# A change to a kernel

A Trainium2 kernel in Tile. Each change is traced through the code before it is run; then its result is given, and at the end why.

## The inputs

From the reference program:

~~~python
D_MODEL = 1024
BATCH = 1
SEQ = 1024
DEPTH = 2
DEC_BATCH = 1
DEC_SEQ = 512
PAST_LEN = 128
N_EVEN = (DEPTH + 1) // 2
N_ODD = DEPTH // 2
BLOCK = 128
ROPE_THETA = 10000.0
EPS = 1e-6
HEAD_DIM = 64
CONV_CH = D_MODEL // 2
CONV_WIDTH = 31
SWA_HEADS = (D_MODEL // 2) // HEAD_DIM
SWA_KV_HEADS = 2
WINDOW = 128
DIFF_HEADS = (D_MODEL // 2) // (2 * HEAD_DIM)
DIFF_WIDTH = DIFF_HEADS * 2 * HEAD_DIM
SSM_INNER = D_MODEL // 2
SSM_HEAD_DIM = 64
SSM_HEADS = SSM_INNER // SSM_HEAD_DIM
SSM_GROUPS = 2
SSM_STATE = 128
SSM_CONV = 5
SSM_CHUNK = 128
SSM_CONV_DIM = SSM_INNER + 2 * SSM_GROUPS * SSM_STATE
EVEN_SPLITS = (2 * CONV_CH, CONV_CH, SWA_HEADS * HEAD_DIM, SWA_KV_HEADS * HEAD_DIM,
               SWA_KV_HEADS * HEAD_DIM, SWA_HEADS * HEAD_DIM)
ODD_SPLITS = (DIFF_WIDTH, DIFF_WIDTH, DIFF_WIDTH, DIFF_WIDTH,
              SSM_INNER, SSM_CONV_DIM, SSM_HEADS, SSM_HEADS)
IN_EVEN = sum(EVEN_SPLITS)
IN_ODD = sum(ODD_SPLITS)
F32 = jnp.float32
~~~

The reference program's inputs, by name, type and shape:

~~~text
x_prompt: float32 [1, 1024, 1024]
x_sample: float32 [1, 512, 1024]
norm_g: float32 [2, 1024]
w_in0: float32 [1, 1024, 2816]
conv_w: float32 [1, 31, 512]
conv_b: float32 [1, 512]
conv_ln_g: float32 [1, 512]
conv_ln_b: float32 [1, 512]
sink: float32 [1, 8]
w_out0: float32 [1, 1024, 1024]
w_in1: float32 [1, 1024, 3600]
lambda_q1: float32 [1, 64]
lambda_k1: float32 [1, 64]
lambda_q2: float32 [1, 64]
lambda_k2: float32 [1, 64]
diff_norm_g: float32 [1, 128]
ssm_conv_w: float32 [1, 5, 1024]
ssm_conv_b: float32 [1, 1024]
dt_bias_f: float32 [1, 8]
dt_bias_b: float32 [1, 8]
a_log_f: float32 [1, 8]
a_log_b: float32 [1, 8]
d_skip: float32 [1, 8]
ssm_norm_g: float32 [1, 512]
w_out1: float32 [1, 1024, 1024]
final_norm_g: float32 [1024]
~~~

## The kernel

This version passes the check below. Parts that the changes do not touch are left out, as marked.

~~~python
import math
from contextlib import ExitStack, nullcontext
import numpy as np
import concourse.bass as bass
import concourse.tile as tile
from concourse import mybir
from concourse._compat import with_exitstack
F32 = mybir.dt.float32
F32R = mybir.dt.float32r
AF = mybir.ActivationFunctionType
ALU = mybir.AluOpType
AX = mybir.AxisListType
PSUM = bass.MemoryType.PSUM
DRAM = bass.MemoryType.DRAM
P = 128
DM = 1024
KT = DM // P
CH = 512
EPS = 1e-6
BIG = -1e30
LAM_INIT = 0.8 - 0.6 * math.exp(-0.3 * 1)
PC_G0, PC_G1, PC_GF, PC_CB, PC_LG, PC_LB = 0, 8, 16, 24, 28, 32
PC_CW = 36
PC_SB = PC_CW + 124
PC_SW = PC_SB + 8
PC_DG = PC_SW + 40
PC_SG = PC_DG + 1
PC_DTB = PC_SG + 4
PC_AL = PC_DTB + 1
NPRM = PC_AL + 1
RW_SINK, RW_DS, RW_LAM = 0, 8, 16
NROW = 16 + 256
PHASES = {
    "A1": (dict(cs=2, a=2, xs=1, fir=3, y6=5), dict(pjx=4, msx=1)),
    "A2": (dict(raw=2, v2=1, k4=3, v4=1, ct=4, ss=1, m2=1, sq=1, pT=5, pr=10, q6=2), dict(pjx=1, s1=3, trx=1)),
    "B1a": (dict(ct=10, ss=1, sq=1, dt=3, m2=3, a=3, y6=2), dict(pjx=4, msx=1)),
    "B1z": (dict(zr=2, zw=8, vw=8), dict(pjx=5)),
    "B1b": (dict(rk=2, lk=4, cs=2, p4=4, x3=2, bc=2, xd=2, y=2, t=1, nx=4, pb=1, yc=2, zt=1), dict(sg=1, msx=2, trx=1)),
    "B2": (dict(k4=4, v2=2, v4=2, q6=2, raw=2, pr=4, m2=2, sq=1, pT=3, ss=1, ct=2), dict(s1=2, trx=1)),
    "O1": (dict(sq=4, ct=16, ss=1, fin=16), dict(pjx=5)),
}
SHARED = dict(wr=3, e2=4, bcs=1)
BANKS = dict(pj=1, tr=1, ms=1)
@with_exitstack
def trunk_kernel(ctx, tc, x_p, x_s, xt_p, xt_s, w0, w1, wz, wdt, wo0, wo1, prm_d, row_d, cos_d, sin_d, cst_d, dlt_d, y_p, y_s):
    nc = tc.nc
    V, S, G, T_ = nc.vector, nc.scalar, nc.gpsimd, nc.tensor
    dma = nc.sync.dma_start
    def pool(name, bufs, **kw):
        return ctx.enter_context(tc.tile_pool(name=name, bufs=bufs, **kw))
# ... lines 51 to 57 left out
    def nm(s):
        cnt[0] += 1
        return f"{s}_{cnt[0]}"
    ph = {}
    def phase(name):
        if "stack" in ph:
            ph["stack"].close()
        st = ExitStack()
        if name is not None:
            ph["sb"], ph["ps"] = PHASES[name]
            kw = {} if not ph.get("on") else {"reuse_waits": "tile"}
            ph["on"] = True
            ph["sbp"] = {t: st.enter_context(tc.tile_pool(name=f"s{name}_{t}", bufs=1, **kw)) for t in ph["sb"]}
            ph["psp"] = {t: st.enter_context(tc.tile_pool(name=f"p{name}_{t}", bufs=1, space=PSUM, **kw))
                         for t in ph["ps"]}
        ph["stack"] = st
    def sb(tag, shape, dt=F32):
        if tag in SHARED:
            return wp.tile(list(shape), dt, tag=tag, name=nm(tag), bufs=SHARED[tag])
        return ph["sbp"][tag].tile(list(shape), dt, tag=tag, name=nm(tag), bufs=ph["sb"][tag])
    def pm(tag, shape=(P, CH)):
        extra = ph["ps"].get(tag + "x", 0)
        if extra:
            n = ph[tag] = (ph.get(tag, -1) + 1) % (BANKS[tag] + extra)
            if n >= BANKS[tag]:
                tag += "x"
        if tag in BANKS:
            return pp.tile(list(shape), F32, tag=tag, name=nm(tag), bufs=BANKS[tag])
        return ph["psp"][tag].tile(list(shape), F32, tag=tag, name=nm(tag), bufs=ph["ps"][tag])
    def x16():
        return xp.tile([P, KT, CH], F32R, tag="x16", name=nm("x16"))
    def tiny(n, tag, bufs=3):
        return tp.tile([P, n], F32, tag=tag, name=nm(tag), bufs=bufs)
    def const(shape, name, src=None, dt=F32):
        t = cp.tile(list(shape), dt, tag=name, name=name)
        if src is not None:
            dma(out=t, in_=src)
        return t
    def dram(shape, name, dt=F32):
        return dp.tile(list(shape), dt, tag=name, name=name)
    PAIR = (P, 2, CH)
    QUAD = (P, 4, P)
    HEADS = (P, 8, 64)
    prm = const([P, NPRM], "prm")
    cst = const([P, 5, P], "cst")
    ident = cst[:, 0, :]
    m_le, m_gt, m_ge, m_lt = (cst[:, i, :] for i in (1, 2, 3, 4))
    ones = const([P, P], "ones")
    V.memset(ones, 1.0)
    mean_w = const([P, P], "mean_w")
    V.memset(mean_w, 1.0 / 512)
    mhalf = const([P, 12], "mhalf")
    V.memset(mhalf, -0.5)
    SQ = [(x_p, y_p, 0, 2), (x_s, y_s, 2, 1)]
    XT = [xt_p, xt_s]
    CHUNKS = [(0, 0), (0, 1), (1, 0)]
    def xin(g):
        s, c = CHUNKS[g]
        return SQ[s][0].rearrange("(k p) t -> p k t", p=P)[:, :, c * CH:(c + 1) * CH]
    def yout(g):
        s, c = CHUNKS[g]
        return SQ[s][1].rearrange("(k p) t -> p k t", p=P)[:, :, c * CH:(c + 1) * CH]
    def pos(g):
        c = CHUNKS[g][1]
        return slice(c * CH, (c + 1) * CH)
    def tok(g):
        return slice(g * CH, (g + 1) * CH)
    TT = 3 * CH
    NBT = TT // P
    R = NBT * 8
    x1d = dram([P, KT, TT], "x1d")
    x2d = dram([P, KT, TT], "x2d")
    catd = [dram([P, KT, TT], f"cat{i}d") for i in range(2)]
    qd = [dram([4, P, TT], f"q{i}d") for i in range(2)]
    kd = [dram([1 if i == 0 else 4, P, TT], f"k{i}d") for i in range(2)]
    vd = [dram([1 if i == 0 else 4, P, NBT, P], f"v{i}d") for i in range(2)]
    gd = [dram([P, 4, TT], f"g{i}d") for i in range(3)]
    xbd = dram([P, NBT, 768], "xbd")
    bcd = dram([P, 4, TT], "bcd")
# ... lines 137 to 140 left out
    def rstd_of(ssq, n, scale, eps=None):
        v = tiny(12, "v")
        if eps is None:
            V.tensor_scalar(out=v[:, 0:n], in0=ssq, scalar1=scale, scalar2=EPS, op0=ALU.mult, op1=ALU.add)
        else:
            V.scalar_tensor_tensor(out=v[:, 0:n], in0=ssq, scalar=scale, in1=eps, op0=ALU.mult, op1=ALU.add)
        r = tiny(12, "r")
        G.tensor_tensor(out=r[:, 0:n], in0=v[:, 0:n], in1=mhalf[:, 0:n], op=ALU.pow)
        return r
    def tok_sum(slabs, n=4, tag="ms"):
        acc = pm(tag, (P, 12))[:, 0:n]
        for t in range(n):
            for i, sl in enumerate(slabs):
                T_.matmul(acc[:, t:t + 1], sl[:, t * P:(t + 1) * P], ones[:, 0:1],
                          start=(i == 0), stop=(i == len(slabs) - 1))
        return acc
    def tok_bcast(r, n=4, copy=True):
        bc = pm("ms", (P, n * P))
        for t in range(n):
            ph["last"] = T_.matmul(bc[:, t * P:(t + 1) * P], r[:, t:t + 1].to_broadcast([P, P]), ident,
                                   start=True, stop=True)
        if not copy:
            return bc
        o = sb("bcs", (P, n * P))
        S.activation(out=o, in_=bc, func=AF.Copy)
        return o
    def split_into(x, xh, xl, eng, g=None):
        if g is None:
            S.activation(out=xh, in_=x, func=AF.Copy)
            eng.tensor_tensor(out=xl, in0=x, in1=xh.bitcast(F32), op=ALU.subtract)
        else:
            S.activation(out=xh, in_=x, func=AF.Copy, scale=g)
            V.scalar_tensor_tensor(out=xl, in0=x, scalar=g, in1=xh.bitcast(F32), op0=ALU.mult, op1=ALU.subtract)
    def scaled(x, gcol, k, bc, n=2):
        for i in range(n):
            V.scalar_tensor_tensor(out=x[:, i, :], in0=x[:, i, :], scalar=prm[:, gcol + k + i:gcol + k + i + 1],
                                   in1=bc, op0=ALU.mult, op1=ALU.mult)
    def wide(tag="y6"):
        return sb(tag, (P, 3, CH)) if tag == "y6" else sb("a", (P, 3, CH + 30))[:, :, 0:CH]
    def tok_load(g):
        sq, c = CHUNKS[g]
        if g:
            slot = xp.tile([P, 4, DM], F32, tag="x16", name=nm("x16"))
# ... lines 184 to 192 left out
    def tok_ssq(xt):
        ssq = tiny(12, "ssq")[:, 0:4]
        for t in range(4):
            S.activation(out=xt[t], in_=xt[t], func=AF.Square, accum_out=ssq[:, t:t + 1])
        return ssq
    def x_load(g, ks):
        x, n = [], 3
        for k in range(ks.start, ks.stop, n):
            m = min(n, ks.stop - k)
            t = wide("a" if g == 1 and k == 6 else "y6")[:, 0:m, :]
            dma(out=t, in_=xin(g)[:, k:k + m, :])
            x += [(t, k, m)]
        return x
    def norm_first(x, ssq, copy=True):
        bc = tok_bcast(rstd_of(ssq, 4, 1.0 / DM), 4, copy)
        gate_ins.append(ph["last"])
        xh, xl = x16(), x16()
        for t, k, n in x:
            for i in range(n):
                scaled(t[:, i:i + 1, :], PC_G0, k + i, bc, 1)
                split_into(t[:, i, :], xh[:, k + i, :], xl[:, k + i, :], G if (k + i) // 3 == 1 else V)
        return xh, xl
    gate_ins = []
    HK = KT // 2
    def load_w(src, n=P, order=(0, 1), early=False):
        r = {}
        for i in order:
            if early:
                raw = sb("xs", (P, HK, P))
                wh, wl = (sb("fir", (P, HK, P), F32R) for _ in range(2))
            else:
                raw = sb("wr", (P, HK, P))[:, :, 0:n]
                wh, wl = (wp.tile([P, HK, P], F32R, tag=tg, name=nm(tg))[:, :, 0:n] for tg in ("wh", "wl"))
            dma(out=raw, in_=src[:, HK * i:HK * i + HK, :])
            S.activation(out=wh, in_=raw, func=AF.Copy)
            G.tensor_tensor(out=wl, in0=raw, in1=wh.bitcast(F32), op=ALU.subtract)
            r[i] = (wh, wl)
        return r
    def proj(w, x, m=P, ks=tuple(range(KT)), after=None, k0=0):
        xh, xl = x
        acc = pm("pj")[0:m, 0:xh.shape[2]]
        if after is None:
            after, held = ph.get("hold"), ks[0:1]
        else:
            held = [k for k in ks if k >= k0]
        for k in ks:
            wh, wl = w[k // HK]
            kk = k % HK
            with nullcontext() if after is None or k not in held else tc.issue_after(after.ins):
                T_.matmul(acc, wh[:, kk, :], xh[:, k, :], start=(k == ks[0]), stop=False)
                T_.matmul(acc, wh[:, kk, :], xl[:, k, :], start=False, stop=False)
                T_.matmul(acc, wl[:, kk, :], xh[:, k, :], start=False, stop=(k == ks[-1]))
        return acc
    phase("A1")
    s = [tok_ssq(tok_load(0))]
    dma(out=prm, in_=prm_d)
    x = [x_load(0, range(0, 3))]
    dma(out=cst, in_=cst_d[:, 0:5, :])
    wg = load_w(w0[1], order=(0,))
    x[0] += x_load(0, range(3, 8))
    wg.update(load_w(w0[1], order=(1,)))
    wv = load_w(w0[0], order=(0,))
    wv.update(load_w(w0[0], order=(1,), early=True))
    xt = [tok_load(1)]
    x += [x_load(1, range(8))]
    xt += [tok_load(2)]
    s += [tok_ssq(xt[0])]
    xn = [norm_first(x[0], s[0], False), norm_first(x[1], s[1])]
    s += [tok_ssq(xt[1])]
    xn += [norm_first(x_load(2, range(8)), s[2])]
    w_first = wg, wv
    rows = const([P, 16], "rows", row_d[0, 0:16].partition_broadcast(P))
    cs_ = {}
    def load_cs():
        for n, src in (("cos", cos_d), ("sin", sin_d)):
            cs_[n] = sb("cs", (P, 1024))
            dma(out=cs_[n], in_=src)
    cr = const([P, 4, P], "cr", dt=F32R)
    ngt = sb("fir", (P, 3, P))
    dma(out=ngt, in_=cst_d[:, 5:8, :])
    V.tensor_copy(out=cr[:, 0, :], in_=ident)
    V.tensor_copy(out=cr[:, 1:4, :], in_=ngt)
    ident_r, neg_lo, neg_hi = cr[:, 0, :], cr[:, 1, :], cr[:, 3, :]
    cwh = const([P, 4, 32], "cwh")
    V.memset(cwh, 0.0)
    V.tensor_scalar(out=cwh[:, :, 0:31], in0=prm[:, PC_CW:PC_CW + 124].rearrange("p (j t) -> p j t", j=4), scalar1=0.5,
                    scalar2=None, op0=ALU.mult)
    cws = const([P, 4, 16], "cws")
    V.tensor_tensor(out=cws, in0=cwh[:, :, 0::2], in1=cwh[:, :, 1::2], op=ALU.add)
    cb2 = const([P, 4], "cb2")
    V.tensor_scalar(out=cb2, in0=prm[:, PC_CB:PC_CB + 4], scalar1=2.0, scalar2=None, op0=ALU.mult)
    dgs = const([P, 1], "dgs")
    V.tensor_scalar(out=dgs, in0=prm[:, PC_DG:PC_DG + 1], scalar1=1.0 - LAM_INIT, scalar2=None, op0=ALU.mult)
    nsink = const([P, 8], "nsink")
    V.tensor_scalar(out=nsink, in0=rows[:, RW_SINK:RW_SINK + 8], scalar1=-1.0, scalar2=None, op0=ALU.mult)
    acoef = const([40, 1], "acoef")
    S.activation(out=acoef, in_=prm[0:40, PC_AL:PC_AL + 1], func=AF.Exp)
    V.tensor_scalar(out=acoef, in0=acoef, scalar1=-1.0, scalar2=None, op0=ALU.mult)
    lt0 = sb("fir", (P, 2, 2, 64))
    dma(out=lt0.rearrange("p a b d -> p (a b d)"), in_=row_d[0, RW_LAM:RW_LAM + 256].partition_broadcast(P))
    lpr = sb("fir", (P, 2, 64))
    V.tensor_tensor(out=lpr, in0=lt0[:, :, 0, :], in1=lt0[:, :, 1, :], op=ALU.mult)
    ls = const([P, 2], "ls")
    V.tensor_reduce(out=ls, in_=lpr, axis=AX.X, op=ALU.add)
    S.activation(out=ls, in_=ls, func=AF.Exp)
    nlam = const([P, 1], "nlam")
    V.tensor_tensor(out=nlam, in0=ls[:, 1:2], in1=ls[:, 0:1], op=ALU.subtract)
    V.tensor_scalar(out=nlam, in0=nlam, scalar1=-LAM_INIT, scalar2=None, op0=ALU.add)
    rk, lk, cyc = [], [], {"n": -1}
    def load_rk():
        t = sb("p4", (P, 768))[0:35]
        dma(out=t, in_=dlt_d)
        for i in range(4):
            if i < 2:
                r = sb("rk", (35, 8, P), F32R)
                for h in range(2):
                    V.tensor_copy(out=r[:, 4 * h:4 * h + 4, :], in_=t[:, 0:512].rearrange("p (a b) -> p a b", a=4))
                rk.append(r)
            l = sb("lk", (35, 2, P), F32R)
            V.tensor_copy(out=l, in_=t[:, 512:768].rearrange("p (a b) -> p a b", a=2))
            lk.append(l)
    def gate(acc, dst):
        t = sb("e2", (P, CH))
        S.activation(out=t, in_=acc, func=AF.Silu)
        dma(out=dst, in_=t)
    def gate2(acc, dst):
        t = sb("e2", (P, CH))
        S.activation(out=t, in_=acc, func=AF.Tanh, scale=0.5)
        V.scalar_tensor_tensor(out=t, in0=t, scalar=1.0, in1=acc, op0=ALU.add, op1=ALU.mult)
        dma(out=dst, in_=t)
    def rope(acc, scale, g, dst):
        cs = pos(g)
        r, rs = sb("e2", (P, CH)), sb("e2", (P, CH))
        S.activation(out=r, in_=acc, func=AF.Copy, scale=scale)
        for b in range(4):
            o = b ^ 1
            dma(out=rs[32 * b:32 * b + 32, :], in_=r[32 * o:32 * o + 32, :])
        V.tensor_tensor(out=r, in0=r, in1=cs_["cos"][:, cs], op=ALU.mult)
        G.tensor_tensor(out=rs, in0=rs, in1=cs_["sin"][:, cs], op=ALU.mult)
        V.tensor_tensor(out=r, in0=r, in1=rs, op=ALU.add)
        dma(out=dst[:, tok(g)], in_=r)
    def to_tok(src, n=4):
        pt = pm("tr", (P, n, P))
        for t in range(n):
            T_.transpose(pt[:, t, :], src[:, t * P:(t + 1) * P], ident)
        return pt
    def vproj(acc, g, dst):
        vt = sb("e2", (P, CH))
        S.activation(out=vt, in_=acc, func=AF.Copy)
        pt = to_tok(vt)
        vo = sb("e2", QUAD)
        S.activation(out=vo, in_=pt, func=AF.Copy)
        dma(out=dst[:, 4 * g:4 * g + 4, :], in_=vo)
    def each(w, fn):
        for g in range(3):
            fn(proj(w, xn[g]), g)
    def padded(pad):
        a = sb("a", (P, 3, CH + 2 * pad))
        for g, o in ((0, 0), (1, pad + CH), (2, 0), (2, pad + CH)):
            V.memset(a[:, g, o:o + pad], 0.0)
        return a
    def halo(a, pad):
        V.tensor_copy(out=a[:, 0, pad + CH:2 * pad + CH], in_=a[:, 1, pad:2 * pad])
        V.tensor_copy(out=a[:, 1, 0:pad], in_=a[:, 0, CH:CH + pad])
    GO = (2, 0, 1)
    cv, cvs = [], {}
    def glu_units(j):
        st_ = {}
        def one(g):
            if g == 0:
                st_["w"] = (load_w(w0[2 * j + 1]), load_w(w0[2 * j])) if j else w_first
                st_["a"] = padded(15)
            wg, wv = st_["w"]
            th = sb("e2", (P, CH))
            S.activation(out=th, in_=proj(wg, xn[g]), func=AF.Tanh, scale=0.5)
            V.scalar_tensor_tensor(out=st_["a"][:, g, 15:15 + CH], in0=th, scalar=1.0, in1=proj(wv, xn[g], after=gate_ins[g + 1] if j == 0 and g < 2 else None, k0=(2, 4, 0)[g]),
                                   op0=ALU.add, op1=ALU.mult)
        return st_, [lambda g=g: one(g) for g in range(3)]
    def conv_units(j, st_):
        def begin():
# ... lines 373 to 384 left out
        def taps(s0, s1):
            a, xs, f = st_["a"], st_["xs"], st_["f"]
            for t in range(s0, s1):
                V.scalar_tensor_tensor(out=f[0], in0=a[:, :, 2 * t + 1:2 * t + 512:2], scalar=cwh[:, j, 2 * t:2 * t + 1],
                                       in1=f[0], op0=ALU.mult, op1=ALU.add)
                if t < 15:
                    V.scalar_tensor_tensor(out=f[1], in0=a[:, :, 2 * t:2 * t + 513:2],
                                           scalar=cwh[:, j, 2 * t + 1:2 * t + 2], in1=f[1], op0=ALU.mult, op1=ALU.add)
                V.scalar_tensor_tensor(out=f[2], in0=xs[:, :, t:t + 256], scalar=cws[:, j, t:t + 1],
                                       in1=f[2], op0=ALU.mult, op1=ALU.add)
        def end():
            f = st_["f"]
            y = sb("y6", (P, 3, CH))
            V.tensor_tensor(out=y[:, :, 1::2], in0=f[0], in1=f[1][:, :, 1:257], op=ALU.add)
            V.tensor_tensor(out=f[0], in0=f[0], in1=f[1][:, :, 0:256], op=ALU.add)
            V.tensor_tensor(out=y[:, :, 0::2], in0=f[2], in1=f[0], op=ALU.subtract)
            cv.append(y)
            if j == 1:
                cvs["s"] = wide()
            if j:
                V.tensor_tensor(out=cvs["s"], in0=cv[0] if j == 1 else cvs["s"], in1=y, op=ALU.add)
        return [begin] + [lambda i=i: taps(i, i + 3) for i in range(1, 16, 3)] + [end]
    def conv_ln():
        sm = cvs["s"]
# ... lines 409 to 424 left out
        for j in range(4):
            dma(out=catd[0][:, j, :], in_=cv[j].rearrange("p g t -> p (g t)"))
    def load_k(src, t0, T):
        kk = []
        for t in range(2):
            lr = slice(64 - 64 * t, 128 - 64 * t)
            raw = sb("raw", (P, T))
            for a in range(2):
                dma(out=raw[64 * a:64 * a + 64], in_=src[64 * t:64 * t + 64, t0:t0 + T])
            kt = sb("k4", (P, T), F32R)
            S.activation(out=kt, in_=raw, func=AF.Copy)
            G.tensor_tensor(out=kt[lr], in0=raw[lr], in1=kt[lr].bitcast(F32), op=ALU.subtract)
            kk.append(kt)
        return kk
    def load_q(n, srcs):
        raw = sb("raw", (P, 2, n))
        for t in range(2):
            for a in range(2):
                srcs(raw[64 * a:64 * a + 64, t], t)
        q = sb("q6", (P, 3, n), F32R)
        S.activation(out=q[:, 0:2], in_=raw, func=AF.Copy)
        for t in range(2):
            hr = slice(64 * t, 64 * t + 64)
            G.tensor_tensor(out=q[hr, 2], in0=raw[hr, t], in1=q[hr, t].bitcast(F32), op=ALU.subtract)
        return q
    def swa_units(s):
        _, _, g0, ncs = SQ[s]
        t0, T = g0 * CH, ncs * CH
        NB = T // P
        st_ = {}
        def start():
            st_["k"] = load_k(kd[0][0], t0, T)
            raw = sb("raw", (P, NB, 2, 64))
            dma(out=raw.rearrange("p b g d -> p b (g d)"), in_=vd[0][0, :, t0 // P:t0 // P + NB, :])
            vt = sb(f"v{NB // 2}", (P, NB, 2, P), F32R)
            S.activation(out=vt[:, :, :, 0:64], in_=raw, func=AF.Copy)
            G.tensor_tensor(out=vt[:, :, :, 64:128], in0=raw, in1=vt[:, :, :, 0:64].bitcast(F32), op=ALU.subtract)
            st_["v"] = vt
            fetch_q(0)
        def fetch_q(b):
            tq = slice(t0 + b * P, t0 + (b + 1) * P)
            q = load_q(CH, lambda d, t: dma(out=d.rearrange("p (j t) -> p j t", j=4),
                                            in_=qd[0][:, 64 * t:64 * t + 64, tq].rearrange("j p t -> p j t")))
            st_["q", b] = q.rearrange("p g (j t) -> p g j t", j=4)
        def scores(b, g):
            kk = st_["k"]
            k0, k1 = max(b - 1, 0), min(b + 2, NB)
            nk = k1 - k0
            if g == 1 and b + 1 < NB:
                fetch_q(b + 1)
            q = st_["q", b]
# ... lines 476 to 479 left out
                o = pm("s1")[:, 0:nk * P]
                ph["seen"] = T_.matmul(o, q[:, g, j, :], kk[g][:, k0 * P:k1 * P], start=True, stop=False)
                T_.matmul(o, q[hr, 2, j, :], kk[g][hr, k0 * P:k1 * P], start=False, stop=False)
                T_.matmul(o.rearrange("p (b c) -> p b c", c=P), ident_r, cr[:, (1 if k0 < b else 2):(4 if k1 > b + 1 else 3), :],
                          start=False, stop=True)
                mx = nmx[:, j:j + 1]
                V.tensor_reduce(out=mx, in_=o, axis=AX.X, op=ALU.max, negate=True)
                V.tensor_tensor(out=mx, in0=mx, in1=nsink[:, 4 * g + j:4 * g + j + 1], op=ALU.min)
                pr = sb("pr", (P, 384))[:, 0:nk * P]
                S.activation(out=pr, in_=o, func=AF.Exp, bias=mx, accum_out=den[:, j:j + 1])
                prs.append(pr)
            es = tiny(4, "es")
            V.tensor_tensor(out=es, in0=nmx, in1=rows[:, RW_SINK + 4 * g:RW_SINK + 4 * g + 4], op=ALU.add)
            S.activation(out=es, in_=es, func=AF.Exp)
            V.tensor_tensor(out=den, in0=den, in1=es, op=ALU.add)
            V.reciprocal(out=den, in_=den)
            for j in range(4):
                G.tensor_scalar(out=prs[j], in0=prs[j], scalar1=den[:, j:j + 1], scalar2=1.0, op0=ALU.mult,
                                op1=ALU.mult)
        def values(b, g):
            vtok, prs = st_["v"], st_[b, g]
            k0, k1 = max(b - 1, 0), min(b + 2, NB)
            nk = k1 - k0
            hr = slice(64 * g, 64 * g + 64)
            if g == 0:
                st_["o"] = sb("m2", QUAD)
            ot = st_["o"]
            oacc = pm("ms", QUAD)
            for kb in range(nk):
                pt = pm("tr", QUAD)
                for j in range(4):
                    T_.transpose(pt[:, j, :], prs[j][:, kb * P:(kb + 1) * P], ident)
                ph_, pl_ = sb("pT", QUAD, F32R), sb("pT", QUAD, F32R)
                split_into(pt, ph_, pl_, V)
                T_.matmul(oacc, vtok[:, k0 + kb, g, :], ph_, start=(kb == 0), stop=False)
                T_.matmul(oacc, vtok[:, k0 + kb, g, :], pl_, start=False, stop=(kb == nk - 1))
            S.activation(out=ot[hr], in_=oacc[hr], func=AF.Copy)
            V.tensor_tensor(out=ot[hr], in0=ot[hr], in1=oacc[64 - 64 * g:128 - 64 * g], op=ALU.add)
            if g:
                dma(out=catd[0][:, 4:8, t0 + b * P:t0 + (b + 1) * P], in_=ot)
        def unit(i):
            if i < 2 * NB:
                scores(i // 2, i % 2)
            if i:
                values((i - 1) // 2, (i - 1) % 2)
            if i == 2 * NB - 1:
                values(i // 2, i % 2)
        return [start] + [lambda i=i: unit(i) for i in range(2 * NB)]
    KO = {4: tuple(range(8)), 0: (4, 5, 6, 7, 0, 1, 2, 3)}
    def cat_units(st_, cat, gts, g, gcol=None):
        def one(k, first):
            if first:
                st_["c"] = x16(), x16()
            xh, xl = st_["c"]
            t = sb("ct", (P, CH))
            dma(out=t, in_=cat[:, k, tok(g)])
            if k in gts:
                u = sb("ct", (P, CH))
                dma(out=u, in_=gts[k][:, k % 4, tok(g)])
                V.scalar_tensor_tensor(out=t, in0=t, scalar=0.5, in1=u, op0=ALU.mult, op1=ALU.mult)
            gk = None if gcol is None or k < 4 else prm[:, gcol + k - 4:gcol + k - 3]
            split_into(t, xh[:, k, :], xl[:, k, :], V if k % 3 else G, gk)
        ks = KO[0 if gcol else 4]
        return [lambda k=k: one(k, k == ks[0]) for k in ks]
    def out_units(wo, load, res, spill, g, k0, keep=False):
        st_ = {"t": []}
        def tile_(j):
            w = load_w(wo[j], P, (0, 1) if k0 else (1, 0))
            rt = sb("ct" if keep else "e2", (P, CH))
            dma(out=rt, in_=res(g, j))
            V.tensor_tensor(out=rt, in0=proj(w, st_["c"], P, KO[k0]), in1=rt, op=ALU.add)
            if keep:
                st_["t"].append(rt)
            else:
                dma(out=spill[:, j, tok(g)], in_=rt)
            if j == 0:
                st_["ss"] = sb("ss", (P, CH))
                S.activation(out=st_["ss"], in_=rt, func=AF.Square)
            else:
                sq = sb("sq", (P, CH))
                S.activation(out=sq, in_=rt, func=AF.Square)
                V.tensor_tensor(out=st_["ss"], in0=st_["ss"], in1=sq, op=ALU.add)
        return st_, load(st_), [lambda j=j: tile_(j) for j in range(KT)]
    def out_norm(st_, spill, g, gcol, last):
        bc = tok_bcast(rstd_of(tok_sum([st_["ss"]]), 4, 1.0 / DM), 4, False)
        if not last:
            xh, xl = x16(), x16()
        for k in range(KT):
            if st_["t"]:
                t = st_["t"][k]
            else:
                t = sb("ct", (P, CH))
                dma(out=t, in_=spill[:, k, tok(g)])
            V.scalar_tensor_tensor(out=t, in0=t, scalar=prm[:, gcol + k:gcol + k + 1], in1=bc, op0=ALU.mult, op1=ALU.mult)
            if last:
                dma(out=yout(g)[:, k, :], in_=t)
            else:
                split_into(t, xh[:, k, :], xl[:, k, :], V if k % 3 else G)
        if not last:
            xn[g] = (xh, xl)
    def keep_w(src, st_, j):
        if j % 2 == 0:
            st_["b"] = xp.tile([P, KT, 4, P], F32R, tag="x16", name=nm("x16"))
        st_[j] = {}
        for i in (0, 1):
            raw = sb("wr", (P, HK, P))
            dma(out=raw, in_=src[:, HK * i:HK * i + HK, :])
            a, b = (st_["b"][:, HK * i:HK * i + HK, 2 * (j % 2) + v, :] for v in range(2))
            split_into(raw, a, b, G if i else V)
            st_[j][i] = a, b
    def out_last(wo, w, x, res, g, gcol, k0):
        n = CH // 2
        xh, xl = x
        for h in range(2):
            ts = slice(h * n, h * n + n)
            fin, ss = [], None
            for j in range(KT):
                if j not in w:
                    keep_w(wo[j], w, j)
                rt = sb("fin", (P, n))
                dma(out=rt, in_=res(g, j)[:, ts])
                acc = proj(w[j], (xh[:, :, ts], xl[:, :, ts]), P, KO[k0])
                V.tensor_tensor(out=rt, in0=acc, in1=rt, op=ALU.add)
                fin.append(rt)
                sq = sb("sq", (P, n))
                S.activation(out=sq, in_=rt, func=AF.Square)
                if ss is None:
                    ss = sq
# ... lines 608 to 610 left out
            for k in range(KT):
                V.scalar_tensor_tensor(out=fin[k], in0=fin[k], scalar=prm[:, gcol + k:gcol + k + 1], in1=bc,
                                       op0=ALU.mult, op1=ALU.mult)
                dma(out=yout(g)[:, k, ts], in_=fin[k])
    def xbc(j):
# ... lines 616 to 622 left out
        V.tensor_scalar(out=acc, in0=a[:, :, 0:CH], scalar1=prm[:, wc:wc + 1],
                        scalar2=prm[:, PC_SB + j:PC_SB + j + 1], op0=ALU.mult, op1=ALU.add)
# ... lines 625 to 630 left out
        if j < 6:
            for g in range(3):
                pt = to_tok(acc[:, g, :])
                vo = sb("m2", QUAD)
                S.activation(out=vo, in_=pt, func=AF.Copy)
                dma(out=xbd[:, 4 * g:4 * g + 4, j * P:(j + 1) * P], in_=vo)
    def tok_units(n, evac):
        hi, lo = [], []
        def start():
            for i in range(4):
                raw = sb("zr", (P, 2, CH))
                dma(out=raw, in_=wz[n, :, 2 * i:2 * i + 2, :])
                h, l = (sb("zv"[n] + "w", (P, 2, CH), F32R) for _ in range(2))
                for a in range(2):
                    split_into(raw[:, a, :], h[:, a, :], l[:, a, :], V if a else G)
                    hi.append(h[:, a, :])
                    lo.append(l[:, a, :])
        def one(g, t):
            xh, xl = xn[g]
            ts = slice(t * P, (t + 1) * P)
            acc = pm("pj")
            for k in range(KT):
                T_.matmul(acc, xh[:, k, ts], hi[k], start=(k == 0), stop=False)
                T_.matmul(acc, xh[:, k, ts], lo[k], start=False, stop=False)
                T_.matmul(acc, xl[:, k, ts], hi[k], start=False, stop=(k == KT - 1))
            evac(acc, 4 * g + t)
        return [start] + [lambda g=g, t=t: one(g, t) for g in GO for t in range(4)]
    def v_evac(acc, b):
        vo = sb("e2", (P, CH))
        S.activation(out=vo, in_=acc, func=AF.Copy)
        dma(out=vd[1][:, :, b, :].rearrange("h p d -> p h d"), in_=vo.rearrange("p (h d) -> p h d", h=4))
    a_t = cp.tile([P, 2, NBT, 8], F32, tag="a_t", name="a_t")
    d_t = cp.tile([P, 2, NBT, 8], F32, tag="d_t", name="d_t")
    ed = cp.tile([P, 2, 3, NBT, 8], F32, tag="ed", name="ed")
    def dtproj():
# ... lines 666 to 670 left out
        V.scalar_tensor_tensor(out=e, in0=xb, scalar=-1.0, in1=xb, op0=ALU.mult, op1=ALU.max)
        S.activation(out=e, in_=e, func=AF.Exp, scale=-1.0)
        V.tensor_scalar(out=u, in0=e, scalar1=1.0, scalar2=None, op0=ALU.add)
        V.scalar_tensor_tensor(out=e, in0=u, scalar=-1.0, in1=e, op0=ALU.add, op1=ALU.subtract)
        S.activation(out=u, in_=u, func=AF.Ln)
        V.tensor_tensor(out=u, in0=u, in1=e, op=ALU.subtract)
        V.scalar_tensor_tensor(out=u, in0=xb, scalar=0.0, in1=u, op0=ALU.max, op1=ALU.add)
        V.tensor_scalar(out=e, in0=u, scalar1=acoef, scalar2=None, op0=ALU.mult)
        for g in range(3):
            for src, dst in ((u, d_t), (e, a_t)):
                pt = pm("ms", (P, 4, 40))
                for t in range(4):
                    T_.transpose(pt[:, t, :], src[:, g, t * P:(t + 1) * P], ident[0:40, 0:40])
                for f in range(2):
                    V.tensor_copy(out=dst[:, f, 4 * g:4 * g + 4, :], in_=pt[:, :, 32 * f:32 * f + 8])
        for f, mats in enumerate(((m_le, m_gt, ones), (m_ge, m_lt, ones))):
            pd = pm("ms", (P, 3, NBT, 8))
# ... lines 688 to 690 left out
        V.tensor_tensor(out=ed[:, :, 1], in0=ed[:, :, 1], in1=d_t, op=ALU.mult)
# ... lines 692 to 709 left out
    def bch(a):
        return a.unsqueeze(2).to_broadcast([P, 8, 64])
    def ssd_units(s):
        _, _, g0, ncs = SQ[s]
        b0, NB = g0 * 4, ncs * 4
        st_ = {"prev": None}
        def load_x(b):
            t = sb("x3", (P, 768))
            dma(out=t, in_=xbd[:, b0 + b, :])
            return t
# ... lines 720 to 734 left out
        def back(b):
            if b == NB - 1:
                st_["prev"] = None
            state(load_x(b), b, 1)
            dma(out=pvd[:, b0 + b - 1, :], in_=st_["prev"].rearrange("p h d -> p (h d)"))
        def main(b):
# ... lines 741 to 768 left out
            G.tensor_tensor(out=y, in0=x8, in1=bch(rows[:, RW_DS:RW_DS + 8]), op=ALU.mult)
            yd = pm("ms", HEADS)
            for h in range(8):
                T_.matmul(yd[:, h, :], es[0][:, h, :], x8[:, h, :], start=True, stop=True)
            V.tensor_tensor(out=y, in0=y, in1=yd, op=ALU.add)
            prevs = [st_["prev"], None]
            if b < NB - 1:
                pb = sb("pb", HEADS)
                dma(out=pb, in_=pvd[:, b0 + b, :].rearrange("p (h d) -> p h d", h=8))
                prevs[1] = pb
            for f in range(2):
                if prevs[f] is None:
                    continue
                yo = pm("ms", HEADS)
                for g in range(2):
                    T_.matmul(yo[:, 4 * g:4 * g + 4, :], bc[:, 2 + g, :], prevs[f][:, 4 * g:4 * g + 4, :],
                              start=True, stop=True)
                t = sb("t", HEADS)
                V.tensor_tensor(out=t, in0=yo, in1=bch(ed[:, f, 0, b0 + b, :]), op=ALU.mult)
                V.tensor_tensor(out=y, in0=y, in1=t, op=ALU.add)
            if b < NB - 1:
                state(xb, b, 0)
            yf = y.rearrange("p h d -> p (h d)")
            z = sb("zt", (P, CH))
            dma(out=z, in_=zd[:, b0 + b, :])
            V.tensor_tensor(out=yf, in0=yf, in1=z, op=ALU.mult)
            ssq = tiny(12, "ssq")[:, 0:1]
            S.activation(out=z, in_=yf, func=AF.Square, accum_out=ssq)
            r = rstd_of(ssq, 1, 1.0 / 512)
            V.tensor_scalar(out=yf, in0=yf, scalar1=r[:, 0:1], scalar2=None, op0=ALU.mult)
            pt = to_tok(yf)
            yc = sb("yc", QUAD)
            S.activation(out=yc, in_=pt, func=AF.Copy)
            dma(out=catd[1][:, 4:8, (b0 + b) * P:(b0 + b + 1) * P], in_=yc)
        return [lambda b=b: back(b) for b in range(NB - 1, 0, -1)] + [lambda b=b: main(b) for b in range(NB)]
    def diff_kv(s, h):
        _, _, g0, ncs = SQ[s]
        t0, T = g0 * CH, ncs * CH
        NB = T // P
        vt = sb(f"v{NB // 2}", (P, NB, P))
        kk = load_k(kd[1][h], t0, T)
        dma(out=vt, in_=vd[1][h, :, t0 // P:t0 // P + NB, :])
        return kk, vt
    def diff_q(g, h):
        return load_q(CH, lambda d, t: dma(out=d, in_=qd[1][h, 64 * t:64 * t + 64, tok(g)]))
    df = {"end": []}
    def diff_end():
        for o, h, g in df["end"]:
            pt = to_tok(o.rearrange("p c d -> p (c d)"))
            S.activation(out=o.rearrange("p c d -> p (c d)"), in_=pt.rearrange("p c q -> p (c q)"), func=AF.Copy, scale=dgs)
            dma(out=catd[1][:, h, tok(g)], in_=o.rearrange("p c d -> p (c d)"))
        df["end"] = []
    def diff_fetch(s, h, c):
        if c == 0:
            df["kv", s, h] = diff_kv(s, h)
        df["q", s, h, c] = diff_q(SQ[s][2] + c, h)
    def diff_units(s, h, after):
        _, _, g0, ncs = SQ[s]
        NB = 4 * ncs
        st_ = {}
        def block(b):
            if b % 4 == 1:
                if b // 4 + 1 < ncs:
                    diff_fetch(s, h, b // 4 + 1)
                elif after is not None:
                    diff_fetch(*after, 0)
            kk, vtok = df["kv", s, h]
            q = df["q", s, h, b // 4]
            if b % 4 == 0:
                st_["o"], st_["e"], st_["s"] = sb("m2", QUAD), tiny(4, "e4"), tiny(4, "s4")
            qs = slice((b % 4) * P, (b % 4 + 1) * P)
            nmx, den = tiny(2, "nmx2"), tiny(2, "den2")
            prs, o = [], None
            for t in range(2):
                hr = slice(64 * t, 64 * t + 64)
                if ncs > 1 or t == 0:
                    o = pm("s1", PAIR)
                for kc in range(ncs):
                    ks = slice(kc * CH, (kc + 1) * CH)
                    d = o[:, kc if ncs > 1 else t, :]
                    ph["seen"] = T_.matmul(d, q[:, t, qs], kk[t][:, ks], start=True, stop=False)
                    T_.matmul(d, q[hr, 2, qs], kk[t][hr, ks], start=False, stop=True)
                if ncs > 1:
                    V.tensor_reduce(out=nmx[:, t:t + 1], in_=o, axis=AX.XY, op=ALU.max, negate=True)
                elif t:
                    V.tensor_reduce(out=nmx, in_=o, axis=AX.X, op=ALU.max, negate=True)
                if ncs > 1 or t:
                    for u in ((t,) if ncs > 1 else (0, 1)):
                        pr = sb("pr", (P, ncs, CH))
                        S.activation(out=pr, in_=o if ncs > 1 else o[:, u:u + 1, :], func=AF.Exp, bias=nmx[:, u:u + 1],
                                     accum_out=den[:, u:u + 1])
                        prs.append(pr)
            V.tensor_scalar(out=st_["e"][:, b % 4:b % 4 + 1], in0=den[:, 0:1], scalar1=den[:, 0:1], scalar2=EPS,
                            op0=ALU.mult, op1=ALU.mult)
            V.reciprocal(out=den[:, 1:2], in_=den[:, 1:2])
            V.scalar_tensor_tensor(out=den[:, 1:2], in0=den[:, 1:2], scalar=nlam, in1=den[:, 0:1], op0=ALU.mult,
                                   op1=ALU.mult)
            V.scalar_tensor_tensor(out=prs[0], in0=prs[1], scalar=den[:, 1:2], in1=prs[0], op0=ALU.mult, op1=ALU.add)
            oacc = pm("ms", (P, P))
            for kc in range(ncs):
                pt = to_tok(prs[0][:, kc, :])
                pT = sb("pT", QUAD)
                S.activation(out=pT, in_=pt, func=AF.Copy)
                for i in range(4):
                    kt = 4 * kc + i
# ... lines 874 to 881 left out
        def unit(b):
            block(b)
            if b % 4 == 2:
                diff_end()
        return [lambda b=b: unit(b) for b in range(NB)]
    def merge(a, f):
        na, nf, j = len(a), len(f), 0
        for i, u in enumerate(a):
            u()
            while j < nf and (j + 1) * na <= (i + 1) * nf:
                f[j]()
                j += 1
        for u in f[j:]:
            u()
    def spread(a, groups, hold=None):
        at = [[] for _ in range(len(a) + 1)]
        for f, p0, p1 in groups:
            for i, u in enumerate(f):
                at[min(len(a), p0 + i * (p1 - p0) // len(f))].append(u)
        seen = []
        for i, u in enumerate(a):
            run(at[i])
            u()
            seen.append(ph.get("seen"))
            ph["hold"] = seen[-1 - hold] if hold is not None and len(seen) > hold else None
        run(at[-1])
        ph["hold"] = None
    def tile_units(i, w, fn, order=(2, 0, 1)):
        st_ = {}
        def one(g):
            if g == order[0]:
                st_["w"] = load_w(w[i])
            fn(proj(st_["w"], xn[g]), g)
        return [lambda g=g: one(g) for g in order]
    N3 = (0, 1, 2)
    def kqv0(i):
        if i == 0:
            return tile_units(8, w0, lambda acc, g: rope(acc, 1.0, g, kd[0][0]), N3)
        if i == 1:
            return tile_units(9, w0, lambda acc, g: vproj(acc, g, vd[0][0]), N3)
        return tile_units(8 + i, w0, lambda acc, g: rope(acc, 0.125, g, qd[0][i - 2]), N3)
    def ag(j):
        return tile_units(18 + j, w0, lambda acc, g: gate2(acc, gd[0][:, j, tok(g)]), N3)
    def bg(j, order=N3):
        return tile_units(14 + j, w0, lambda acc, g: gate2(acc, gd[1][:, j, tok(g)]), order)
    def run(us):
        for u in us:
            u()
    gl = [glu_units(j) for j in range(4)]
    cu = [conv_units(j, gl[j][0]) for j in range(4)]
    run(gl[0][1])
    load_cs()
    q = [kqv0(i) for i in range(6)]
    merge(gl[1][1] + q[0], cu[0])
    merge(gl[2][1] + q[1], cu[1])
    merge(gl[3][1] + q[2], cu[2])
    merge(q[3] + q[4] + q[5], cu[3])
    conv_ln()
    run(ag(0) + ag(1))
    phase("A2")
    res0 = lambda g, j: xin(g)[:, j, :]
    so = [out_units(wo0, lambda st_, g=g: cat_units(st_, catd[0], {k: gd[k // 4] for k in range(8)}, g), res0, x1d, g, 4) for g in range(3)]
    uS, uP = swa_units(1), swa_units(0)
    merge(uS + uP[:3], ag(2) + ag(3) + bg(0) + bg(1) + bg(2, (2,)) + bg(3, (2,)))
    f, c = bg(2, (0, 1)) + bg(3, (0, 1)), so[2][1]
    merge(uP[3:10], c[0:2] + f[0:1] + c[2:4] + f[1:2] + c[4:6] + f[2:3] + c[6:] + f[3:])
    run(so[0][1])
    spread(uP[10:], [(so[2][2], 2, 7)], 2)
    out_norm(so[2][0], x1d, 2, PC_G1, False)
    phase("B1a")
    run(so[0][2])
    run(so[1][1])
    out_norm(so[0][0], x1d, 0, PC_G1, False)
    run(so[1][2])
    out_norm(so[1][0], x1d, 1, PC_G1, False)
    dtproj()
    for j in range(8):
        xbc(j)
    def kq1(h):
        return (tile_units(8 + 2 * h, w1, lambda acc, g: rope(acc, 1.0, g, kd[1][h]))
                + tile_units(9 + 2 * h, w1, lambda acc, g: rope(acc, 0.125, g, qd[1][h])))
    def cg(h):
        return tile_units(16 + h, w1, lambda acc, g: gate2(acc, gd[2][:, h, tok(g)]))
    phase("B1z")
    zu, vu = tok_units(0, lambda acc, b: gate(acc, zd[:, b, :])), tok_units(1, v_evac)
    run(zu[:6] + vu[:1] + zu[6:] + vu[1:])
    phase("B1b")
    load_cs()
    load_rk()
    sS, sP = ssd_units(1), ssd_units(0)
    units = []
    for i in range(0, 16):
        units += sP[i:i + 1] + (sS[i // 2:i // 2 + 1] if i % 2 == 0 else [])
    fl = kq1(0) + kq1(1) + kq1(2) + kq1(3)
    merge(units[:14], fl[:4])
    merge(units[14:], fl[4:])
    phase("B2")
    res1 = lambda g, j: x1d[:, j, tok(g)]
    so = [out_units(wo1, lambda st_, g=g: cat_units(st_, catd[1], {k: gd[2] for k in range(4)}, g, PC_SG), res1, x2d, g, 0, g == 0) for g in range(3)]
    dS = [u for h in range(4) for u in diff_units(1, h, (1, h + 1) if h < 3 else (0, 0))]
    dP = [u for h in range(4) for u in diff_units(0, h, (0, h + 1) if h < 3 else None)]
    diff_fetch(1, 0, 0)
    spread(dS + dP, [
        (cg(0) + cg(1), 3, 16),
        (cg(2) + cg(3), 17, 32),
        (so[2][1], 32, 36),
        (so[2][2], 36, 48),
        (so[0][1][:7], 40, 44)])
    diff_end()
    run(so[0][1][7:])
    out_norm(so[2][0], x2d, 2, PC_GF, True)
    phase("O1")
    run(so[1][1])
    w = {}
    run(so[0][2][:4])
    for j in range(4):
        so[0][2][4 + j]()
        keep_w(wo1[j], w, j)
    out_norm(so[0][0], x2d, 0, PC_GF, True)
    out_last(wo1, w, so[1][0]["c"], res1, 1, PC_GF, 0)
    phase(None)
def _tiles(w, cols):
    n = len(cols) // 128
    a = np.asarray(w)[:, cols].reshape(8, 128, n, 128)
    return np.ascontiguousarray(a.transpose(2, 1, 0, 3))
def _cols(v):
    return np.asarray(v).reshape(-1, 128).T
def _rope_tables():
    inv = (np.float32(1.0) / np.power(np.float32(10000.0), np.arange(0, 64, 2, dtype=np.float32) / np.float32(64)))
    f = np.arange(1024, dtype=np.float32)[:, None] * inv.astype(np.float32)[None, :]
    c, s = np.cos(f.astype(np.float64)).T, np.sin(f.astype(np.float64)).T
    cos = np.concatenate([c, c, c, c], axis=0).astype(np.float32)
    sin = np.concatenate([-s, s, -s, s], axis=0).astype(np.float32)
    return np.ascontiguousarray(cos), np.ascontiguousarray(sin)
def _consts():
    i = np.arange(128)
    r, c = i[:, None], i[None, :]
    big = np.float32(BIG)
    m = [r == c, r <= c, r > c, r >= c, r < c]
    m = [a.astype(np.float32) for a in m]
    m.append(np.where(c < r, big, np.float32(0)))
    m.append(np.zeros_like(m[-1]))
    m.append(np.where(c > r, big, np.float32(0)))
    return np.ascontiguousarray(np.stack(m, axis=1).astype(np.float32))
def _delta():
    d = np.zeros((35, 6, 128), np.float32)
    for i in range(3):
        for h in range(4):
            d[4 * i + h, h] = 1.0
    d[32:35, 4:6] = 1.0
    return np.ascontiguousarray(d.reshape(35, 768))
def kernel(**inputs):
    import concourse.bacc as _bacc
    from concourse.bass_utils import run_bass_kernel_spmd as _run
    inp = {k: np.asarray(v) for k, v in inputs.items()}
    ar = np.arange
    w_in0, w_in1 = inp["w_in0"][0], inp["w_in1"][0]
    o_ag, o_q, o_k, o_v, o_bg = 1024, 1536, 2048, 2176, 2304
    hp = np.concatenate([np.concatenate([64 * j + ar(64), 64 * (4 + j) + ar(64)]) for j in range(4)])
    c0 = []
    for j in range(4):
        c0 += [128 * j + ar(128), 512 + 128 * j + ar(128)]
    c0 += [o_k + ar(128), o_v + ar(128), o_q + hp, o_bg + hp, o_ag + ar(512)]
    c1 = [2560 + ar(1024)]
# ... lines 1046 to 1051 left out
    wo0 = inp["w_out0"][0][np.concatenate([ar(512), 512 + hp])]
    wo1 = inp["w_out1"][0]
    prm = np.zeros((128, NPRM), np.float32)
    prm[:, PC_G0:PC_G0 + 8] = _cols(inp["norm_g"][0])
# ... lines 1056 to 1065 left out
    prm[:, PC_DG] = inp["diff_norm_g"][0]
    prm[:, PC_SG:PC_SG + 4] = _cols(inp["ssm_norm_g"][0])
    prm[0:8, PC_DTB], prm[32:40, PC_DTB] = inp["dt_bias_f"][0], inp["dt_bias_b"][0]
    prm[0:8, PC_AL], prm[32:40, PC_AL] = inp["a_log_f"][0], inp["a_log_b"][0]
# ... lines 1070 to 1072 left out
    arrays = {
# ... lines 1074 to 1082 left out
        "in_wo0": _tiles(wo0, ar(1024)),
        "in_wo1": _tiles(wo1, ar(1024)),
        "in_prm": prm,
        "in_row": np.ascontiguousarray(row.astype(np.float32)),
# ... lines 1087 to 1092 left out
    args = [nc.dram_tensor(k, v.shape, mybir.dt.from_np(v.dtype), kind="ExternalInput").ap() for k, v in arrays.items()]
    for k, n in (("out_p", 1024), ("out_s", 512)):
        args.append(nc.dram_tensor(k, (1024, n), F32, kind="ExternalOutput").ap())
# ... lines 1096 to 1100 left out
~~~

## The check

Each version is built for the chip and then run in the instruction-level simulator with its race detector on. The run must end, and the outputs must be finite and agree with the reference within bounds. A version can fail by a data race, a semaphore race, a deadlock, NaN or inf, wrong values, a read of memory that it has not written, or a refusal by the build. The simulator fills memory that was never written with NaN and refuses most reads of bytes that still belong to an earlier tile. Tile gives a tile its slot at its first write; tiles of one tag take their slots in the order in which the code first writes them, while other ready work may be reordered; a deadlock over slots is found when the kernel is built.

## Change 1, to the kernel above

~~~diff
--- before.py
+++ after.py
@@ -283,6 +283,8 @@
     V.tensor_scalar(out=cb2, in0=prm[:, PC_CB:PC_CB + 4], scalar1=2.0, scalar2=None, op0=ALU.mult)
     dgs = const([P, 1], "dgs")
     V.tensor_scalar(out=dgs, in0=prm[:, PC_DG:PC_DG + 1], scalar1=1.0 - LAM_INIT, scalar2=None, op0=ALU.mult)
+    dgh = const([P, 1], "dgh")
+    V.tensor_scalar(out=dgh, in0=dgs, scalar1=0.5, scalar2=None, op0=ALU.mult)
     nsink = const([P, 8], "nsink")
     V.tensor_scalar(out=nsink, in0=rows[:, RW_SINK:RW_SINK + 8], scalar1=-1.0, scalar2=None, op0=ALU.mult)
     acoef = const([40, 1], "acoef")
@@ -526,7 +528,7 @@
                 values(i // 2, i % 2)
         return [start] + [lambda i=i: unit(i) for i in range(2 * NB)]
     KO = {4: tuple(range(8)), 0: (4, 5, 6, 7, 0, 1, 2, 3)}
-    def cat_units(st_, cat, gts, g, gcol=None):
+    def cat_units(st_, cat, gts, g, gcol=None, skip=()):
         def one(k, first):
             if first:
                 st_["c"] = x16(), x16()
@@ -540,7 +542,7 @@
             gk = None if gcol is None or k < 4 else prm[:, gcol + k - 4:gcol + k - 3]
             split_into(t, xh[:, k, :], xl[:, k, :], V if k % 3 else G, gk)
         ks = KO[0 if gcol else 4]
-        return [lambda k=k: one(k, k == ks[0]) for k in ks]
+        return [lambda k=k: one(k, k == ks[0]) for k in ks if k not in skip]
     def out_units(wo, load, res, spill, g, k0, keep=False):
         st_ = {"t": []}
         def tile_(j):
@@ -815,6 +817,14 @@
     def diff_end():
         for o, h, g in df["end"]:
             pt = to_tok(o.rearrange("p c d -> p (c d)"))
+            if h == 3 and g < 2:
+                xh, xl = so[g][0]["c"]
+                u = sb("ct", (P, CH))
+                dma(out=u, in_=gd[2][:, h, tok(g)])
+                V.scalar_tensor_tensor(out=u, in0=pt.rearrange("p c q -> p (c q)"), scalar=dgh, in1=u, op0=ALU.mult,
+                                       op1=ALU.mult)
+                split_into(u, xh[:, h, :], xl[:, h, :], V)
+                continue
             S.activation(out=o.rearrange("p c d -> p (c d)"), in_=pt.rearrange("p c q -> p (c q)"), func=AF.Copy, scale=dgs)
             dma(out=catd[1][:, h, tok(g)], in_=o.rearrange("p c d -> p (c d)"))
         df["end"] = []
@@ -977,23 +987,20 @@
     merge(units[14:], fl[4:])
     phase("B2")
     res1 = lambda g, j: x1d[:, j, tok(g)]
-    so = [out_units(wo1, lambda st_, g=g: cat_units(st_, catd[1], {k: gd[2] for k in range(4)}, g, PC_SG), res1, x2d, g, 0, g == 0) for g in range(3)]
+    so = [out_units(wo1, lambda st_, g=g: cat_units(st_, catd[1], {k: gd[2] for k in range(4)}, g, PC_SG, (3,) if g < 2 else ()), res1, x2d, g, 0, g == 0) for g in range(3)]
     dS = [u for h in range(4) for u in diff_units(1, h, (1, h + 1) if h < 3 else (0, 0))]
     dP = [u for h in range(4) for u in diff_units(0, h, (0, h + 1) if h < 3 else None)]
     diff_fetch(1, 0, 0)
     spread(dS + dP, [
         (cg(0) + cg(1), 3, 16),
         (cg(2) + cg(3), 17, 32),
-        (so[2][1], 32, 36),
-        (so[2][2], 36, 48),
-        (so[0][1][:7], 40, 44)])
+        (so[2][1], 32, 36), (so[2][2], 36, 48), (so[0][1], 36, 39), (so[1][1][:4], 43, 47)])
     diff_end()
-    run(so[0][1][7:])
     out_norm(so[2][0], x2d, 2, PC_GF, True)
     phase("O1")
-    run(so[1][1])
+    run(so[1][1][4:])
     w = {}
-    run(so[0][2][:4])
+    run(so[0][2][0:4])
     for j in range(4):
         so[0][2][4 + j]()
         keep_w(wo1[j], w, j)
~~~

### Trace

1. The diff, hunk by hunk.
 - `dgh`: a new [P,1] constant, `dgs` times 0.5, 4 bytes per partition, written on VectorE.
 - `cat_units(..., skip=())`: drops the units whose k is in `skip`. `ks[0]` is still taken from the full order.
 - `diff_end`: for `h == 3 and g < 2`, the transposed PSUM tile `pt` is multiplied by `dgh` and the gate, then split directly into `so[g][0]["c"]`. The write to `catd[1]` is skipped. It uses tag `ct` and two x16 tiles.
 - Phase B2: chunks 0 and 1 use skip `(3,)`. `so[0][1]` moves from 40..44 to `36, 39`. `so[1][1][:4]` is placed at `43, 47`. `run(so[0][1][7:])` is removed, and O1 runs `so[1][1][4:]`.
 - `run(so[0][2][0:4])` is the same slice as before.

2. `dgh`. It reads `dgs`, written by the instruction just above on the same engine. The Trainium skill's VectorE page warns that the DRAIN does not make a same-engine read-after-write safe. Both accesses are to ordinary Tile tiles, so the dependency is tracked and gets its wait. The factor is right: `gate2` stores (tanh + 1)·acc, twice the silu, and `cat_units` multiplies by 0.5. The old path applied `dgs` and then 0.5, so `dgh` carries both.

3. Operands in the new `diff_end` branch. `scalar_tensor_tensor` has in0 = `pt` (PSUM, [P,512]), scalar = `dgh` (SBUF pointer) and in1 = `u` (SBUF, [P,512]), with output to SBUF. The PSUM page allows VectorE one PSUM tensor input, and there is exactly one. All start at partition 0. `split_into` then uses ScalarE for `xh` and VectorE for `xl`, all in SBUF. In-place `u` has the same pattern for input and output. Nothing illegal here.

4. The name `so` inside `diff_end`. It is a variable of the enclosing kernel function, read at call time. Every `diff_end` call comes after B2's `so = [...]`, so the B2 list is used. Does `["c"]` exist by then? For g = 0 it is set by the first unit of `so[0][1]` (k = 4, which is `ks[0]`) at position 36. For g = 1 it is set by `so[1][1][0]` at position 43. The flush times follow.

5. Positions in `spread`. `dS` has 4 heads × 4 blocks, indices 0..15. `dP` has 4 heads × 8 blocks: h=0 at 16..23, h=1 at 24..31, h=2 at 32..39, h=3 at 40..47. `unit(b)` runs `block(b)` and then `diff_end()` only when `b % 4 == 2`. A group's `o` is made at `b % 4 == 0` and covers four blocks, so it is not full before `b % 4 == 3`. The lines of `block` that fill `o` and append it to `df["end"]` are partly left out; the printed `o` allocation and four-column layout fix the earliest useful flush.
 - h=2, g=0: blocks 32..35, next flush at b=6, index 38.
 - h=2, g=1: blocks 36..39, flush at h=3 b=2, index 42.
 - h=3, g=0: blocks 40..43, flush at index 46.
 - h=3, g=1: blocks 44..47, flush at the `diff_end()` after `spread`.
 So `so[0]["c"]` (36) precedes 46, and `so[1]["c"]` (43) precedes the final flush. Both exist.

6. Slots of x16. The pool's count is in left-out lines, but six tiles must be live for the three `xn` pairs. The last `cg` unit is at 17 + 23·15//24 = 31, so the `xn` readers are all emitted before `so[2]` takes two tiles at 32. Then `so[0]` takes two at 36 and `so[1]` two at 43, six in all. O1's `keep_w` for j = 0..3 needs two more, which `so[2]` frees after its projections, all emitted by position 48. No cycle is seen.

7. Does each moved `so[0]` unit still read written data? The units are k = 4,5,6,7,0,1,2 (seven after the skip), placed at 36 + i·3//7:
 - i=0,1,2 (k=4,5,6): 36.
 - i=3,4 (k=7,0): 37.
 - i=5 (k=1): 36 + 15//7 = 38.
 - i=6 (k=2): 36 + 18//7 = 38.
 k = 4..7 come from the SSD phase's `catd[1][:, 4:8, ...]`. k=0 for g=0 was flushed at 16 + 6 = 22, and k=1 at 24 + 6 = 30. k=2 is flushed at 38.

8. Which comes first within index 38? `spread` executes `run(at[i])` and then `u()`. So `dma(out=t, in_=cat[:, k, tok(g)])` with k=2, g=0 is emitted before unit 38, whose `diff_end` emits `dma(out=catd[1][:, h, tok(g)], ...)` with h=2, g=0. In the old placement, 40 + 6·4//7 = 43, the read followed the write by five units. Now it precedes it.

9. Can anything close that? Tile derives dependencies from the traced order: a read emitted before a write becomes a write-after-read, so the later write waits for the read. It cannot repair the order. Earlier writers of `catd[1][:, 2, 0:512]`: the SSD lines write only 4:8, and `diff_end` writes row h once per chunk. `catd[1]` has its own DRAM tag. No printed line fills these bytes sooner.

10. What the read brings. `catd[1][:, 2, tok(0)]` has never been written, so the DMA reads the NaN fill. Then `V.scalar_tensor_tensor(out=t, in0=t, scalar=0.5, in1=u, ...)` multiplies `t` by the gate, and `split_into` fills `xh[:, 2, :]` and `xl[:, 2, :]` from it. Chunk 0's projections contract over k=2, so all of its output depends on these bytes. The access stays inside `catd[1]`, whose bytes no earlier tile has held, and is ordered against the later write, so it is neither a race nor a stale-tile refusal.

11. Remaining places. `so[1][1][:4]` at 43..46 covers only k = 4..7, from SSD. `so[1][1][4:]` in O1 covers k = 0,1,2 for g=1, the last flushed at 42. `so[2][1]` at 32..35 needs chunk 2, whose h=3 flush is at 18. These hold.

12. Weighing. The one fault is certain on every schedule: chunk 0's head-2 read is emitted one unit too early. Its cause is unwritten DRAM, and its expected first sign is the NaN fill entering VectorE and the outputs. A report as an unwritten read is the nearest alternative. The forecast is NaN.

Verdict before the run: it produces NaN or inf (chance of passing: 4 in 100).

### Result

The version produced NaN or inf.

~~~text
NonfiniteError: cat1d_83 has 65536 nan elements, 100%
~~~

## Trying a fix

Step 8 found it: `cat1d_83` is `catd[1]`, and 65536 elements, 100%, is 128 × 512, the whole k=2 chunk-0 read that index 38 emits before its store. The last of `so[0][1]`'s seven units needs index 39; the others may stay early.

~~~diff
--- before.py
+++ after.py
@@ -995,5 +995,5 @@
         (cg(0) + cg(1), 3, 16),
         (cg(2) + cg(3), 17, 32),
-        (so[2][1], 32, 36), (so[2][2], 36, 48), (so[0][1], 36, 39), (so[1][1][:4], 43, 47)])
+        (so[2][1], 32, 36), (so[2][2], 36, 48), (so[0][1], 36, 40), (so[1][1][:4], 43, 47)])
     diff_end()
     out_norm(so[2][0], x2d, 2, PC_GF, True)
~~~

With the end at 40, k=2 lands at 36 + 24//7 = 39, after index 38 has stored head 2, so the read waits for that store. k=0 and k=1 land at 38, long after their stores at 22 and 30. Tile counts and first-write order stay the same. The remaining risk is a fault hidden by the NaN, such as the x16 count or the append in left-out lines; neither looks likely. Chance of passing: 90 in 100.

The patched version passed the check.

The run bears out the order of read and store: one changed number in `spread` is enough, so the append in left-out lines fits too (the patched version was not run on a chip). The patch cures the fault and moves three units one index later: k=6 to 37, k=0 to 38 and k=2 to 39. Only k=2 needed it. The other hunks passed only together, none tested alone; the moved `so[1][1]` units need no mend, their head-2 load coming in O1.

## Why change 1 failed

The rule that decides the case is in two places: `spread` calls `run(at[i])` before `u()`, and Tile takes dependencies from the traced order, so a load traced ahead of its store never waits for it. Before the change, the later placement of `(so[0][1][:7], 40, 44)` protected the load, and nothing else did.

A chip would be harmed too (not run): the load would fetch whatever HBM held, and chunk 0 would be wrong unless the right values happened to lie there.

The trace in hindsight. The forecast was right. Steps 7 and 8 decided it.

Step 6 is false at "17 + 23·15//24 = 31": `cg(2) + cg(3)` has six units, so the last is at 17 + 5·15//6 = 29, still before 32.

Step 12 is off at "the NaN fill entering VectorE and the outputs" as the first sign: the message names the DRAM tensor itself.

Step 5 rested on left-out lines of `block` for when a group joins `df["end"]`; the result fits it. The pool size in step 6 is unprinted. That the `diff_end` branch, `dgh` and `so[1][1][:4]` hold together in the simulator is shown by the patched version, which keeps them.

To carry over. When units are rescheduled in `spread`, compute each unit's index and compare it with the index whose `u()` flushes the DRAM slice it reads; units sharing an index run before that `u()`.
